# A change to a kernel

A Trainium2 kernel in Tile for eight cores. Each change is traced through the code before it is run; then its result is given, and at the end why.

## The inputs

From the reference program:

~~~python
D_MODEL = 2048
BATCH = 1
SEQ = 256
DEPTH = 1
N_MIXERS = 2
EPS = 1e-6
ML_HEADS = 8
ML_DQK = 128
ML_DV = 256
ML_CHUNK = 64
GATE_CAP = 15.0
SW_HEADS = 32
SW_KV_HEADS = 4
SW_HEAD_DIM = 64
SW_WINDOW = 128
SW_BLOCK = 128
D_FF = 5632
CONV_WIDTH = 3
kernel_name = "hybrid_mlstm_swa_convffn_adaln"
_drawn_inputs = setup_float32
def setup_float32(seed: int = 0) -> dict:
    key = jax.random.key(0)
    ks = jax.random.split(key, 24)
    D, F = D_MODEL, D_FF
    H = ML_HEADS
    ml_in = 2 * H * ML_DQK + 2 * H * ML_DV + 2 * H
    sw_in = (SW_HEADS + 2 * SW_KV_HEADS) * SW_HEAD_DIM
    def nrm(k, shape, scale):
        return jax.random.normal(k, shape, jnp.float32) * scale
    f_bias = jnp.linspace(3.0, 6.0, H, dtype=jnp.float32)
    gate_bias = jnp.concatenate([nrm(ks[4], (H,), 0.1), f_bias + nrm(ks[5], (H,), 0.1)])
    return {
        "x": nrm(ks[0], (BATCH, SEQ, D), 1.0),
        "c": nrm(ks[1], (BATCH, D), 1.0),
        "l0_w_mod": nrm(ks[2], (D, 6 * D), 0.5 * D ** -0.5),
        "l0_b_mod": nrm(ks[3], (6 * D,), 0.01),
        "l0_w_in": nrm(ks[6], (D, ml_in), D ** -0.5),
        "l0_gate_bias": gate_bias,
        "l0_h_norm": 1.0 + nrm(ks[7], (H * ML_DV,), 0.02),
        "l0_w_out": nrm(ks[8], (H * ML_DV, D), (H * ML_DV) ** -0.5),
        "l0_w_up": nrm(ks[9], (D, 2 * F), D ** -0.5),
        "l0_conv_w": nrm(ks[10], (CONV_WIDTH, 2 * F), CONV_WIDTH ** -0.5),
        "l0_conv_b": nrm(ks[11], (2 * F,), 0.01),
        "l0_w_down": nrm(ks[12], (F, D), F ** -0.5),
        "l1_w_mod": nrm(ks[13], (D, 6 * D), 0.5 * D ** -0.5),
        "l1_b_mod": nrm(ks[14], (6 * D,), 0.01),
        "l1_w_qkv": nrm(ks[15], (D, sw_in), D ** -0.5),
        "l1_q_norm": 1.0 + nrm(ks[16], (SW_HEAD_DIM,), 0.02),
        "l1_k_norm": 1.0 + nrm(ks[17], (SW_HEAD_DIM,), 0.02),
        "l1_sinks": nrm(ks[18], (SW_HEADS,), 1.0),
        "l1_w_out": nrm(ks[19], (SW_HEADS * SW_HEAD_DIM, D), (SW_HEADS * SW_HEAD_DIM) ** -0.5),
        "l1_w_up": nrm(ks[20], (D, 2 * F), D ** -0.5),
        "l1_conv_w": nrm(ks[21], (CONV_WIDTH, 2 * F), CONV_WIDTH ** -0.5),
        "l1_conv_b": nrm(ks[22], (2 * F,), 0.01),
        "l1_w_down": nrm(ks[23], (F, D), F ** -0.5),
    }
def setup_float32(seed=0):
    import zlib
    import numpy as np
    out = dict(_drawn_inputs(seed))
    spreads = {}
    factors = {'l0_b_mod': 4.938, 'l0_h_norm': 78.974, 'l0_conv_b': 87.613}
    for name, (base, spread) in spreads.items():
        noise = np.random.default_rng([zlib.crc32(name.encode()), seed]).standard_normal(out[name].shape)
        drawn = base * np.exp(spread * noise) if base else spread * noise
        out[name] = __import__('jax').numpy.asarray(drawn.astype(out[name].dtype))
    for name, factor in factors.items():
        out[name] = (out[name] * factor).astype(out[name].dtype)
    return out
def setup_inputs():
    return {k: jnp.asarray(v).astype(jnp.bfloat16) for k, v in setup_float32(0).items()}
~~~

## The kernel

This version passes the check below. Lines that stand in the diff are not repeated here, as marked.

~~~python
import concourse.bass as bass
import concourse.tile as tile
from concourse import mybir
from concourse.masks import make_identity
BF = mybir.dt.bfloat16
F32 = mybir.dt.float32
ACT = mybir.ActivationFunctionType
ALU = mybir.AluOpType
D = 2048
S = 256
NH = 8
DK = 128
DV = 256
FF = 5632
FC = FF // 8
KT = D // 128
EPS = 1e-6
CAP = 15.0
GROUPS = [list(range(8))]
def input_shard_spec():
    return {}
def kernel(tc, ins, outs):
    nc = tc.nc
    with nc.allow_non_contiguous_dma(reason="per-core column slices"), nc.allow_low_precision(
        reason="bf16 operands"
    ):
        _body(tc, nc, ins, outs[0])
def _body(tc, nc, ins, out):
    x_d = ins["x"]
    w_mod = ins["l0_w_mod"]
    w_in = ins["l0_w_in"]
    w_out = ins["l0_w_out"]
    w_up = ins["l0_w_up"]
    w_down = ins["l0_w_down"]
    pe, act, dve, pool, sp = nc.tensor, nc.scalar, nc.vector, nc.gpsimd, nc.sync
    with (
        tc.sbuf_pool(name="per", bufs=1) as per,
        tc.sbuf_pool(name="wk", bufs=3) as wk,
        tc.sbuf_pool(name="wmp", bufs=3) as wmp,
        tc.psum_pool(name="pm", bufs=5) as pm,
        tc.psum_pool(name="pt", bufs=3) as pt,
    ):
        def P(shape, dt, name):
# ... lines 44 to 78 stand in the diff
                       .rearrange("s (j p) -> s j p", p=128))
        gb = P([128, 2], BF, "gb")
        pool.dma_start(out=gb[:], in_=ins["l0_gate_bias"].rearrange("(a h) -> a h", h=8)[:, bass.ds(pid, 1)]
                       .rearrange("a h -> (a h)").partition_broadcast(128))
        pool.dma_start(out=st[12:14, :], in_=ins["l0_h_norm"][bass.ds(pid * 256, 256)].rearrange("(j p) -> j p", p=128))
        for j in range(4):
            src = (ins["l0_conv_w"][j] if j < 3 else ins["l0_conv_b"]).rearrange("(a f) -> a f", a=2)
# ... lines 86 to 99 stand in the diff
        wqk = win[:, KT * 258:KT * 514].rearrange("p (k a n) -> p k a n", k=KT, a=2)
        wo = win[:, KT * 514:KT * 770].rearrange("p (k n) -> p k n", k=KT)
        wg = P([128, KT, 16], BF, "wg")
        sp.dma_start(out=wg[:], in_=win_v[:, :, 6144:6160])
        pool.tensor_copy(wvg[:, :, 256:258], wg[:].rearrange("p k (a h) -> p k a h", a=2)[:, :, :, bass.ds(pid, 1)]
                         .rearrange("p k a h -> p k (a h)"))
        for k in range(0, KT, 2):
            sp.dma_start(out=wvg[:, k:k + 2, 0:256], in_=win_v[:, k:k + 2, bass.ds(2048 + pid * 256, 256)])
        win_qk = win_v[:, :, 0:2048].rearrange("p k (a n) -> p k a n", a=2)
        for k in range(0, KT, 2):
            for a in range(2):
                sp.dma_start(out=wqk[:, k:k + 2, a, :], in_=win_qk[:, k:k + 2, a, bass.ds(pid * 128, 128)])
        for k in range(0, KT, 2):
            sp.dma_start(out=wo[:, k:k + 2, :], in_=win_v[:, k:k + 2, bass.ds(4096 + pid * 256, 256)])
        xs = P([128, 2, 256], BF, "xs")
        sp.dma_start(out=xs[:], in_=x_d[0].rearrange("(t p) d -> p t d", p=128)[:, :, bass.ds(pid * 256, 256)])
        wout = P([128, KT, 256], BF, "wout")
        wout_v = w_out.rearrange("(k p) n -> p k n", p=128)
# ... lines 118 to 143 stand in the diff
                kw = dict(rearrange=pattern) if rearrange else dict(repeat=pattern)
                cc.remote_dma_broadcast_einops(dst, src, remote_sem=sem, **kw)
                cc.wait_inc(sem, 16, acquire=[dst])
            pc = pt.tile([128, 16], BF, name="pc", tag="t")
            pe.transpose(pc[:], c16[:], idb[0:16, 0:16])
            ce = wk.tile([128, 16], F32, name="ce")
            act.activation(ce[:], pc[:], ACT.Exp, scale=-1.0)
            dve.tensor_scalar(ce[:], ce[:], 1.0, None, ALU.add)
            dve.reciprocal(ce[:], ce[:])
# ... lines 153 to 202 stand in the diff
                    pe.matmul(pv[t][:], hmT[:, k, t * 128:(t + 1) * 128], wvg[:, k, :], start=k == 0, stop=k == KT - 1)
# ... lines 204 to 218 stand in the diff
            dve.tensor_scalar(ge[:], ge[:], 1.0, None, ALU.add)
            dve.reciprocal(ge[:], ge[:])
            gc = P([128, 2, 2], F32, "gc")
            dve.tensor_scalar(gc[:].rearrange("p t c -> p (t c)"), ge[:], 2 * CAP, -CAP, ALU.mult, ALU.add)
            ef = P([128, 2], F32, "ef")
            act.activation(ef[:], gc[:, :, 1], ACT.Exp, scale=-1.0)
            nlf = P([128, 2], F32, "nlf")
            act.activation(nlf[:], ef[:], ACT.Ln, bias=1.0)
            pr = pt.tile([1, 512], F32, name="pr", tag="t")
# ... lines 228 to 239 stand in the diff
            dve.tensor_tensor(emr[:], nF[:], mrow[:], ALU.subtract)
            pcl = pt.tile([128, 4], F32, name="pcl", tag="t")
            for t in range(2):
                pe.transpose(pcl[:, t:t + 1], arow[:, t * 128:(t + 1) * 128], idf[0:1, 0:1])
                pe.transpose(pcl[:, 2 + t:3 + t], emr[:, t * 128:(t + 1) * 128], idf[0:1, 0:1])
            acol = P([128, 2], F32, "acol")
# ... lines 246 to 280 stand in the diff
                    pe.matmul(pn[:], pts[s][:], v1[:, s, :], start=s == 0, stop=s == t)
                rd = wk.tile([128, 1], F32, name="rd")
                dve.tensor_scalar(rd[:], pn[:, 256:257], -1.0, em[:, t:t + 1], ALU.mult, ALU.max)
                dve.tensor_tensor(rd[:], rd[:], pn[:, 256:257], ALU.max)
                dve.reciprocal(rd[:], rd[:])
                jk = wk.tile([128, 256], BF, name="jk")
                ssq = wk.tile([128, 1], F32, name="ssq")
                act.activation(jk[:], pn[:, 0:256], ACT.Square, scale=rd[:], accum_out=ssq[:])
                act.activation(ssq[:], ssq[:], ACT.Ln, scale=1.0 / DV, bias=epst[:])
# ... lines 290 to 363 stand in the diff
                        act.activation(sg[:], acc[ft - 5][:], ACT.Silu)
                        dve.tensor_tensor(aT[t][:, ft - 5, :], sg[:], acc[ft][:], ALU.mult)
                    if ft == 10:
                        sg = wk.tile([128, 128], F32, name="sg")
                        act.activation(sg[64:128, :], ac[0:64, :], ACT.Silu)
                        dve.tensor_tensor(aT[t][64:128, 5, :], sg[64:128, :], ac[64:128, :], ALU.mult)
            part_ = per.tile([128, 2, D], BF, name="part", tag="big8")
            part = [part_[:, t, :] for t in range(2)]
            def down(t):
                for cb in range(4):
                    pd = pm.tile([128, 512], F32, name="pd", tag="m")
                    for k in range(6):
                        pe.matmul(pd[:], aT[t][:, k, :], wd[:, k, cb * 512:(cb + 1) * 512], start=k == 0, stop=k == 5)
                    if cb % 2:
                        act.activation(part[t][:, cb * 512:(cb + 1) * 512], pd[:], ACT.Copy)
                    else:
                        dve.tensor_copy(part[t][:, cb * 512:(cb + 1) * 512], pd[:])
                exchange(ev3[t][:], part[t].rearrange("p (s f) -> p s f", s=8), "R p S f -> S p R f", rearrange=True)
            g2b = P([128, 256], F32, "g2b")
            def final(t):
                pf = pm.tile([128, 256], F32, name="pf", tag="m")
                for r in range(8):
                    pe.matmul(pf[:], idb[:], ev3[t][:, r, :], start=r == 0, stop=r == 7)
                f1 = wk.tile([128, 256], F32, name="f1", bufs=2)
                dve.tensor_tensor(f1[:], pf[:], g2b[:], ALU.mult)
                fin = P([128, 256], BF, f"fin{t}")
# ... lines 390 to 405 stand in the diff
            dve.tensor_copy(g2b[:], pgb[:])
            down(0)
            down(1)
            final(0)
            final(1)
~~~

## The check

Each version is built for the chip and then run in the instruction-level simulator with its race detector on. The run must end, and the outputs must be finite and agree with the reference within bounds. A version can fail by a data race, a semaphore race, a deadlock, NaN or inf, wrong values, a read of memory that it has not written, or a refusal by the build. The simulator fills memory that was never written with NaN and refuses most reads of bytes that still belong to an earlier tile. Tile gives a tile its slot at its first write; tiles of one tag take their slots in the order in which the code first writes them, while other ready work may be reordered; a deadlock over slots is found when the kernel is built.

## Change 1, to the kernel above

~~~diff
--- before.py
+++ after.py
@@ -44,35 +44,30 @@
             return per.tile(shape, dt, name=name)
         ev0 = P([128, 8, 4], F32, "ev0")
         ev1 = [P([128, 8, 2, 128], BF, f"ev1_{h}") for h in range(2)]
-        evs = [P([8, 128], F32, f"evs_{h}") for h in range(2)]
-        ev2 = [P([128, 8, 2, 128 + 2 * h], BF, f"ev2_{h}") for h in range(2)]
+        U0, U1 = 129, 128
+        NU = [2 * U0 + 2, 2 * U1 + 2]
+        ev2 = [P([128, 8, NU[h]], BF, f"ev2_{h}") for h in range(2)]
         ev3 = [P([128, 8, 256], BF, f"ev3_{h}") for h in range(2)]
         ev4 = [P([128, 8, 256], BF, f"ev4_{h}") for h in range(2)]
-        shared = [ev0, *ev1, *evs, *ev2, *ev3, *ev4]
-        idb = P([128, 128], BF, "idb")
-        make_identity(nc, idb[:])
-        idf = P([128, 128], F32, "idf")
-        make_identity(nc, idf[:])
-        onesb = P([128, 1], BF, "onesb")
-        dve.memset(onesb[:], 1.0)
-        onesf = P([8, 128], F32, "onesf")
-        dve.memset(onesf[:], 1.0)
-        negf = P([1, 128], F32, "negf")
-        dve.memset(negf[:], -1.0)
-        orow = P([1, 256], F32, "orow")
-        dve.memset(orow[:], 1.0)
-        epst = P([128, 1], F32, "epst")
-        dve.memset(epst[:], EPS)
-        maskT = P([128, 128], BF, "maskT")
-        dve.memset(maskT[:], 0.0)
-        pool.affine_select(out=maskT[:], in_=maskT[:], compare_op=ALU.is_ge, fill=-30000.0,
-                           base=0, pattern=[[1, 128]], channel_multiplier=-1)
+        shared = [ev0, *ev1, *ev2, *ev3, *ev4]
+        c16 = P([16, 128], BF, "c16")
+        sp.dma_start(out=c16[:], in_=ins["c"][0, :].rearrange("(k p) -> k p", p=128))
+        xr = per.tile([128, 2, D], BF, name="xr", tag="big8")
+        def load_x(t):
+            for h in range(2):
+                sp.dma_start(out=xr[:, t, h * 1024:(h + 1) * 1024], in_=x_d[0, t * 128:(t + 1) * 128, h * 1024:(h + 1) * 1024])
+        load_x(0)
         pid = nc.partition_id(engines=[mybir.EngineType.SP, mybir.EngineType.Pool])
-        c16 = P([16, 128], BF, "c16")
-        act.dma_start(out=c16[:], in_=ins["c"][0, :].rearrange("(k p) -> k p", p=128))
-        xr = per.tile([128, 2, D], BF, name="xr", tag="big8")
-        for t in range(2):
-            sp.dma_start(out=xr[:, t, :], in_=x_d[0, t * 128:(t + 1) * 128, :])
+        act.preload_act_table_set("natural_log_exp_and_others")
+        wmod_v = w_mod.rearrange("(k p) (s n) -> p k s n", p=128, s=6)
+        def load_mod(seg):
+            w = wmp.tile([128, KT, 256], BF, name=f"wm{seg}", tag="wm")
+            for k in range(0, KT, 2):
+                sp.dma_start(out=w[:, k:k + 2, :], in_=wmod_v[:, k:k + 2, seg, bass.ds(pid * 256, 256)])
+            return w
+        wsc1 = load_mod(1)
+        wsh1 = load_mod(0)
+        load_x(1)
         st = P([128, 128], BF, "st")
         pool.memset(st[:], 0.0)
         pool.dma_start(out=st[0:12, :], in_=ins["l0_b_mod"].rearrange("(s n) -> s n", s=6)[:, bass.ds(pid * 256, 256)]
@@ -86,14 +81,6 @@
             r0 = 14 + j * 11
             pool.dma_start(out=st[r0:r0 + 10, :], in_=src[:, bass.ds(pid * FC, 640)].rearrange("a (t p) -> a t p", p=128))
             pool.dma_start(out=st[r0 + 10:r0 + 11, :], in_=src[:, bass.ds(pid * FC + 640, 64)])
-        wmod_v = w_mod.rearrange("(k p) (s n) -> p k s n", p=128, s=6)
-        def load_mod(seg):
-            w = wmp.tile([128, KT, 256], BF, name=f"wm{seg}", tag="wm")
-            for k in range(0, KT, 2):
-                sp.dma_start(out=w[:, k:k + 2, :], in_=wmod_v[:, k:k + 2, seg, bass.ds(pid * 256, 256)])
-            return w
-        wsc1 = load_mod(1)
-        wsh1 = load_mod(0)
         win_v = w_in.rearrange("(k p) n -> p k n", p=128)
         win = per.tile([128, KT * 770], BF, name="win", tag="win")
         wvg = win[:, 0:KT * 258].rearrange("p (k n) -> p k n", k=KT)
@@ -118,26 +105,50 @@
         for k in range(0, KT, 2):
             sp.dma_start(out=wout[:, k:k + 2, :], in_=wout_v[:, k:k + 2, bass.ds(pid * 256, 256)])
         wmg1 = load_mod(2)
+        wsc2 = load_mod(4)
         wsh2 = load_mod(3)
-        wsc2 = load_mod(4)
         wu = P([128, KT, 2, FC], BF, "wu")
         wup_v = w_up.rearrange("(k p) (a n) -> p k a n", p=128, a=2)
         for k in range(KT):
+            sp.dma_start(out=wu[:, k, :, 0:256], in_=wup_v[:, k, :, bass.ds(pid * FC, 256)])
+        for k in range(KT):
             for a in range(2):
-                sp.dma_start(out=wu[:, k, a, :], in_=wup_v[:, k, a, bass.ds(pid * FC, FC)])
-        wux = P([128, KT, 2, 64], BF, "wux")
-        for k in range(0, KT, 4):
-            pool.tensor_copy(wux[:, k:k + 4], wu[:, k:k + 4, :, 640:704])
+                sp.dma_start(out=wu[:, k, a, 256:FC], in_=wup_v[:, k, a, bass.ds(pid * FC + 256, FC - 256)])
         wmg2 = load_mod(5)
         wd = per.tile([128, 6, D], BF, name="wd", tag="win")
-        pool.memset(wd[0:64, 5, :], 0.0)
-        for cb in range(4):
-            for k in range(5):
-                sp.dma_start(out=wd[:, k, cb * 512:(cb + 1) * 512],
-                             in_=w_down[bass.ds(pid * FC + k * 128, 128), cb * 512:(cb + 1) * 512])
-            sp.dma_start(out=wd[64:128, 5, cb * 512:(cb + 1) * 512],
-                         in_=w_down[bass.ds(pid * FC + 640, 64), cb * 512:(cb + 1) * 512])
-        with tc.collective(replica_groups=GROUPS, shared_outs=[b[:] for b in shared], sems=11) as cc:
+        dve.memset(wd[0:64, 5, :], 0.0)
+        for k in [5, 0, 1, 2, 3, 4]:
+            for cb in range(4):
+                if k < 5:
+                    sp.dma_start(out=wd[:, k, cb * 512:(cb + 1) * 512],
+                                 in_=w_down[bass.ds(pid * FC + k * 128, 128), cb * 512:(cb + 1) * 512])
+                elif cb % 2 == 0:
+                    sp.dma_start(out=wd[64:128, 5, cb * 512:(cb + 2) * 512],
+                                 in_=w_down[bass.ds(pid * FC + 640, 64), cb * 512:(cb + 2) * 512])
+        idb = P([128, 128], BF, "idb")
+        make_identity(nc, idb[:])
+        idf = P([128, 128], F32, "idf")
+        make_identity(nc, idf[:])
+        onesb = P([128, 1], BF, "onesb")
+        dve.memset(onesb[:], 1.0)
+        onesf = P([128, 128], F32, "onesf")
+        dve.memset(onesf[:], 1.0)
+        negf = P([1, 128], F32, "negf")
+        dve.memset(negf[:], -1.0)
+        orow = P([1, 256], F32, "orow")
+        dve.memset(orow[:], 1.0)
+        epst = P([128, 1], F32, "epst")
+        dve.memset(epst[:], EPS)
+        maskT = P([128, 128], BF, "maskT")
+        dve.memset(maskT[:], 0.0)
+        pool.affine_select(out=maskT[:], in_=maskT[:], compare_op=ALU.is_ge, fill=-30000.0,
+                           base=0, pattern=[[1, 128]], channel_multiplier=-1)
+        v1 = P([128, 2, 257], BF, "v1")
+        dve.memset(v1[:, :, 256:257], 1.0)
+        aT = [P([128, 6, 128], BF, f"aT{t}") for t in range(2)]
+        for t in range(2):
+            dve.memset(aT[t][0:64, 5, :], 0.0)
+        with tc.collective(replica_groups=GROUPS, shared_outs=[b[:] for b in shared], sems=9) as cc:
             sems = list(cc.sems)
             def exchange(dst, src, pattern, rearrange=False):
                 sem = sems.pop(0)
@@ -153,50 +164,63 @@
             sc = P([128, 16], BF, "sc")
             dve.tensor_tensor(sc[:], ce[:], pc[:], ALU.mult)
             xnT = P([128, KT, S], BF, "xnT")
-            for t in range(2):
-                junk = wk.tile([128, D], BF, name="junk", bufs=1)
-                ss = wk.tile([128, 1], F32, name="ss")
-                act.activation(junk[:], xr[:, t, :], ACT.Square, accum_out=ss[:])
-                act.activation(ss[:], ss[:], ACT.Ln, scale=1.0 / D, bias=epst[:])
-                act.activation(ss[:], ss[:], ACT.Exp, scale=-0.5)
-                xn = xr[:, t, :]
-                dve.tensor_scalar(xn, xn, ss[:], None, ALU.mult)
-                for k in range(0, KT, 4):
-                    px = pt.tile([128, 4, 128], BF, name="px", tag="t")
-                    for i in range(4):
-                        pe.transpose(px[:, i, :], xr[:, t, (k + i) * 128:(k + i + 1) * 128], idb[:])
-                    dve.tensor_copy(xnT[:, k:k + 4, t * 128:(t + 1) * 128], px[:])
+            def stats(t):
+                ss = wk.tile([128, 2], F32, name="ss")
+                for h in range(2):
+                    junk = wk.tile([128, D // 2], BF, name="junk", bufs=1)
+                    act.activation(junk[:], xr[:, t, h * 1024:(h + 1) * 1024], ACT.Square, accum_out=ss[:, h:h + 1])
+                s1 = wk.tile([128, 1], F32, name="s1")
+                dve.tensor_tensor(s1[:], ss[:, 0:1], ss[:, 1:2], ALU.add)
+                act.activation(s1[:], s1[:], ACT.Ln, scale=1.0 / D, bias=epst[:])
+                act.activation(s1[:], s1[:], ACT.Exp, scale=-0.5)
+                for h in range(4):
+                    dve.tensor_scalar(xr[:, t, h * 512:(h + 1) * 512], xr[:, t, h * 512:(h + 1) * 512], s1[:], None, ALU.mult)
+            def trans(t, k):
+                px = pt.tile([128, 4, 128], BF, name="px", tag="t")
+                for i in range(4):
+                    pe.transpose(px[:, i, :], xr[:, t, (k + i) * 128:(k + i + 1) * 128], idb[:])
+                return px
+            stats(0)
+            for k in range(0, KT, 4):
+                px = trans(0, k)
+                dve.tensor_copy(xnT[:, k:k + 4, 0:128], px[:])
             pst = pt.tile([128, 58], BF, name="pst", tag="t")
             pe.transpose(pst[:], st[0:58, :], idb[0:58, 0:58])
             cols = P([128, 58], F32, "cols")
             dve.tensor_copy(cols[:], pst[:])
+            wsum = P([128, 11], F32, "wsum")
+            dve.tensor_tensor(wsum[:], cols[:, 14:25], cols[:, 25:36], ALU.add)
+            dve.tensor_tensor(wsum[:], wsum[:], cols[:, 36:47], ALU.add)
             def bm(seg, j):
                 return cols[:, seg * 2 + j:seg * 2 + j + 1]
             def cw(tap, ft):
                 return cols[:, 14 + tap * 11 + ft:14 + tap * 11 + ft + 1]
             def gemv(w, dst, seg):
-                for j in range(2):
-                    ps = pm.tile([128, 1], F32, name="pg", tag="m")
+                ps = pm.tile([128, 2], F32, name="pg", tag="m")
+                for j in range(2):
                     for k in range(KT):
-                        pe.matmul(ps[:], w[:, k, j * 128:(j + 1) * 128], sc[:, k:k + 1], start=k == 0, stop=k == KT - 1)
-                    plus = 1.0 if seg in (1, 4) else 0.0
-                    dve.tensor_scalar(dst[:, j:j + 1], ps[:], bm(seg, j), plus, ALU.add, ALU.add)
+                        pe.matmul(ps[:, j:j + 1], w[:, k, j * 128:(j + 1) * 128], sc[:, k:k + 1], start=k == 0, stop=k == KT - 1)
+                dve.tensor_tensor(dst, ps[:], cols[:, seg * 2:seg * 2 + 2], ALU.add)
             mine0 = P([128, 4], F32, "mine0")
+            dve.tensor_scalar(cols[:, 2:4], cols[:, 2:4], 1.0, None, ALU.add)
+            dve.tensor_scalar(cols[:, 8:10], cols[:, 8:10], 1.0, None, ALU.add)
             gemv(wsc1, mine0[:, 2:4], 1)
             gemv(wsh1, mine0[:, 0:2], 0)
             exchange(ev0[:], mine0[:], "R p f -> S p R f")
+            stats(1)
             hmT = xnT
-            for k in range(KT):
+            def modulate(dst, src, k, on_act):
                 r, j = k // 2, k % 2
-                if k % 3 == 2:
-                    act.activation(hmT[:, k, :], xnT[:, k, :], ACT.Identity, scale=ev0[:, r, 2 + j:3 + j],
-                                   bias=ev0[:, r, j:j + 1])
+                if on_act:
+                    act.activation(dst, src, ACT.Identity, scale=ev0[:, r, 2 + j:3 + j], bias=ev0[:, r, j:j + 1])
                 else:
-                    dve.tensor_scalar(hmT[:, k, :], xnT[:, k, :], ev0[:, r, 2 + j:3 + j], ev0[:, r, j:j + 1],
-                                      ALU.mult, ALU.add)
+                    dve.tensor_scalar(dst, src, ev0[:, r, 2 + j:3 + j], ev0[:, r, j:j + 1], ALU.mult, ALU.add)
+            for k in range(0, KT, 4):
+                px = trans(1, k)
+                for i in range(4):
+                    modulate(hmT[:, k + i, 0:128], xnT[:, k + i, 0:128], k + i, i == 3)
+                    modulate(hmT[:, k + i, 128:256], px[:, i, :], k + i, i % 2 == 0)
             gq = P([128, 2, 2], F32, "gq")
-            v1 = P([128, 2, 257], BF, "v1")
-            dve.memset(v1[:, :, 256:257], 1.0)
             pv = [pm.tile([128, 258], F32, name=f"pv{t}", tag="m") for t in range(2)]
             for k in range(KT):
                 for t in range(2):
@@ -204,15 +228,6 @@
             for t in range(2):
                 dve.tensor_tensor(gq[:, t, :], pv[t][:, 256:258], gb[:], ALU.add)
                 act.activation(v1[:, t, 0:256], pv[t][:, 0:256], ACT.Copy)
-            qkT = []
-            for a in range(2):
-                pq = pm.tile([128, S], F32, name="pq", tag="m")
-                for k in range(KT):
-                    pe.matmul(pq[:], wqk[:, k, a, :], hmT[:, k, :], start=k == 0, stop=k == KT - 1)
-                qt = P([128, S], BF, f"qk{a}")
-                act.activation(qt[:], pq[:], ACT.Copy, scale=DK ** -0.5 if a else 1.0)
-                qkT.append(qt)
-            qT, kT = qkT
             gf = gq[:].rearrange("p t c -> p (t c)")
             ge = P([128, 4], F32, "ge")
             act.activation(ge[:], gf, ACT.Exp, scale=-2.0 / CAP)
@@ -228,12 +243,10 @@
             for t in range(2):
                 pe.transpose(pr[:, t * 128:(t + 1) * 128], gc[:, t, 0:1], idf[:])
                 pe.transpose(pr[:, 256 + t * 128:256 + (t + 1) * 128], nlf[:, t:t + 1], idf[:])
-            rows = P([1, 512], F32, "rows")
-            dve.tensor_copy(rows[:], pr[:])
             nF = P([1, 256], F32, "nF")
-            dve.tensor_tensor_scan(out=nF[:], data0=orow[:], data1=rows[:, 256:512], initial=0.0, op0=ALU.mult, op1=ALU.add)
+            dve.tensor_tensor_scan(out=nF[:], data0=orow[:], data1=pr[:, 256:512], initial=0.0, op0=ALU.mult, op1=ALU.add)
             arow = P([1, 256], F32, "arow")
-            dve.tensor_tensor(arow[:], rows[:, 0:256], nF[:], ALU.add)
+            dve.tensor_tensor(arow[:], pr[:, 0:256], nF[:], ALU.add)
             mrow = P([1, 256], F32, "mrow")
             dve.tensor_tensor_scan(out=mrow[:], data0=arow[:], data1=arow[:], initial=0.0, op0=ALU.max, op1=ALU.max)
             emr = P([1, 256], F32, "emr")
@@ -246,35 +259,39 @@
             dve.tensor_copy(acol[:], pcl[:, 0:2])
             em = P([128, 2], F32, "em")
             act.activation(em[:], pcl[:, 2:4], ACT.Exp)
-            sgT = P([128, 2, S], BF, "sgT")
-            for j in range(2):
-                po = pm.tile([128, S], F32, name="po", tag="m")
-                for k in range(KT):
-                    pe.matmul(po[:], wo[:, k, j * 128:(j + 1) * 128], hmT[:, k, :], start=k == 0, stop=k == KT - 1)
-                eo = wk.tile([128, S], F32, name="eo")
-                act.activation(eo[:], po[:], ACT.Exp, scale=-1.0)
-                dve.tensor_scalar(eo[:], eo[:], 1.0, None, ALU.add)
-                dve.reciprocal(eo[:], eo[:])
-                dve.tensor_scalar(sgT[:, j, :], eo[:], cols[:, 12 + j:13 + j], None, ALU.mult)
+            dms = {}
+            for t in range(2):
+                for s in range(t + 1):
+                    pdm = pt.tile([128, 128], F32, name="pdm", tag="t")
+                    if s == t:
+                        pe.matmul(pdm[:], idb[:], maskT[:], start=True, stop=False)
+                    pe.matmul(pdm[:], negf[:], mrow[:, t * 128:(t + 1) * 128], start=s != t, stop=True)
+                    dm = P([128, 128], F32, f"dm{t}{s}")
+                    act.activation(dm[:], pdm[:], ACT.Exp, bias=acol[:, s:s + 1])
+                    dms[t, s] = dm
+            pq = [pm.tile([128, S], F32, name=f"pq{a}", tag="m") for a in range(2)]
+            for k in range(0, KT, 2):
+                for a in range(2):
+                    for i in range(2):
+                        pe.matmul(pq[a][:], wqk[:, k + i, a, :], hmT[:, k + i, :], start=k + i == 0, stop=k + i == KT - 1)
+            qT = P([128, S], BF, "qT")
+            kT = P([128, S], BF, "kT")
+            act.activation(qT[:], pq[0][:], ACT.Copy)
+            dve.tensor_scalar(kT[:], pq[1][:], DK ** -0.5, None, ALU.mult)
             xsT = P([128, 2, S], BF, "xsT")
             pxs = pt.tile([128, 2, S], BF, name="pxs", tag="t")
             for j in range(2):
                 for t in range(2):
                     pe.transpose(pxs[:, j, t * 128:(t + 1) * 128], xs[:, t, j * 128:(j + 1) * 128], idb[:])
             dve.tensor_copy(xsT[:], pxs[:])
+            heads = {}
             def mlstm(t):
                 pts = []
                 for s in range(t + 1):
                     psc = pm.tile([128, 128], F32, name="psc", tag="m")
                     pe.matmul(psc[:], kT[:, s * 128:(s + 1) * 128], qT[:, t * 128:(t + 1) * 128], start=True, stop=True)
-                    pdm = pt.tile([128, 128], F32, name="pdm", tag="t")
-                    if s == t:
-                        pe.matmul(pdm[:], idb[:], maskT[:], start=True, stop=False)
-                    pe.matmul(pdm[:], negf[:], mrow[:, t * 128:(t + 1) * 128], start=s != t, stop=True)
-                    dm = wk.tile([128, 128], F32, name="dm")
-                    act.activation(dm[:], pdm[:], ACT.Exp, bias=acol[:, s:s + 1])
                     ptl = wk.tile([128, 128], BF, name="ptl")
-                    dve.tensor_tensor(ptl[:], dm[:], psc[:], ALU.mult)
+                    dve.tensor_tensor(ptl[:], dms[t, s][:], psc[:], ALU.mult)
                     pts.append(ptl)
                 pn = pm.tile([128, 257], F32, name="pn", tag="m")
                 for s in range(t + 1):
@@ -290,74 +307,114 @@
                 act.activation(ssq[:], ssq[:], ACT.Exp, scale=-0.5)
                 og = wk.tile([128, 256], BF, name="og")
                 dve.tensor_scalar(og[:], pn[:, 0:256], rd[:], ssq[:], ALU.mult, ALU.mult)
+                heads[t] = og
+            sgT = P([128, 2, S], BF, "sgT")
+            def emit(t):
                 pog = pt.tile([128, 2, 128], BF, name="pog", tag="t")
                 for j in range(2):
-                    pe.transpose(pog[:, j, :], og[:, j * 128:(j + 1) * 128], idb[:])
+                    pe.transpose(pog[:, j, :], heads[t][:, j * 128:(j + 1) * 128], idb[:])
                 o1 = P([128, 2, 128], BF, f"o1_{t}")
                 dve.tensor_tensor(o1[:], pog[:], sgT[:, :, t * 128:(t + 1) * 128], ALU.mult)
                 exchange(ev1[t][:], o1[:], "R p j f -> S p R j f")
+            mlstm(0)
+            po = [pm.tile([128, S], F32, name=f"po{j}", tag="m") for j in range(2)]
+            for k in range(KT):
+                for j in range(2):
+                    pe.matmul(po[j][:], wo[:, k, j * 128:(j + 1) * 128], hmT[:, k, :], start=k == 0, stop=k == KT - 1)
+            mlstm(1)
+            for j in range(2):
+                eo = wk.tile([128, S], F32, name="eo")
+                act.activation(eo[:], po[j][:], ACT.Exp, scale=-1.0)
+                act.activation(eo[:], eo[:], ACT.Ln, bias=1.0)
+                act.activation(eo[:], eo[:], ACT.Exp, scale=-1.0)
+                dve.tensor_scalar(sgT[:, j, :], eo[:], cols[:, 12 + j:13 + j], None, ALU.mult)
+            emit(0)
+            emit(1)
             g1 = P([128, 2], F32, "g1")
-            m2 = P([128, 4], F32, "m2")
+            sc2 = P([128, 2], F32, "sc2")
             g2 = P([128, 2], F32, "g2")
+            gemv(wmg1, g1[:], 2)
+            gemv(wsc2, sc2[:], 4)
             x1T = [P([128, 2, 128], F32, f"x1T{t}") for t in range(2)]
-            hf = [P([128, 2, 128 + 2 * t], BF, f"hf{t}") for t in range(2)]
+            hf = [P([128, NU[t]], BF, f"hf{t}") for t in range(2)]
             x1 = [P([128, 256], F32, f"x1_{t}") for t in range(2)]
+            gemv(wsh2, hf[0][:, 0:2 * U0].rearrange("p (j n) -> p j n", j=2)[:, :, 128:129].rearrange("p j n -> p (j n)"), 3)
             def attn_out(t):
+                u = [U0, U1][t]
                 py = pm.tile([128, 2, 128], F32, name="py", tag="m")
                 for j in range(2):
                     for k in range(KT):
                         pe.matmul(py[:, j, :], wout[:, k, j * 128:(j + 1) * 128], ev1[t][:, k // 2, k % 2, :],
                                   start=k == 0, stop=k == KT - 1)
+                sq = wk.tile([128, 2, 128], BF, name="sq")
+                prs = pt.tile([128, 1], F32, name="prs", tag="t")
                 for j in range(2):
                     dve.scalar_tensor_tensor(x1T[t][:, j, :], py[:, j, :], g1[:, j:j + 1],
                                              xsT[:, j, t * 128:(t + 1) * 128], ALU.mult, ALU.add)
-                sq = wk.tile([128, 2, 128], BF, name="sq")
-                act.activation(sq[:], x1T[t][:], ACT.Square)
-                prs = pt.tile([1, 128], F32, name="prs", tag="t")
-                for j in range(2):
-                    pe.matmul(prs[:], onesb[:], sq[:, j, :], start=j == 0, stop=j == 1)
-                rs = P([1, 128], F32, f"rs{t}")
-                dve.tensor_copy(rs[:], prs[:])
-                exchange(evs[t][:], rs[:], "R p f -> S (R p) f")
-                prb = pt.tile([128, 128], F32, name="prb", tag="t")
-                pe.matmul(prb[:], onesf[:], evs[t][:], start=True, stop=True)
-                rb = wk.tile([128, 128], F32, name="rb")
-                act.activation(rb[:], prb[:], ACT.Ln, scale=1.0 / D, bias=epst[:])
-                act.activation(rb[:], rb[:], ACT.Exp, scale=-0.5)
-                o = 2 * t
-                if t:
-                    dve.tensor_copy(hf[1][:, :, 0:2], hf[0][:, :, 126:128])
-                for j in range(2):
-                    z = wk.tile([128, 128], F32, name="z")
-                    dve.tensor_tensor(z[:], x1T[t][:, j, :], rb[:], ALU.mult)
-                    dve.tensor_scalar(hf[t][:, j, o:o + 128], z[:], m2[:, 2 + j:3 + j], m2[:, j:j + 1], ALU.mult, ALU.add)
-                exchange(ev2[t][:], hf[t][:], "R p j f -> S p R j f")
+                    act.activation(sq[:, j, :], x1T[t][:, j, :], ACT.Square)
+                    dve.tensor_scalar(hf[t][:, j * u:j * u + 128], x1T[t][:, j, :], sc2[:, j:j + 1], None, ALU.mult)
+                for j in range(2):
+                    pe.matmul(prs[:], sq[:, j, :], onesb[:], start=j == 0, stop=j == 1)
+                dve.tensor_copy(hf[t][:, 2 * u:2 * u + 1], prs[:])
+                dve.tensor_tensor(hf[t][:, 2 * u + 1:2 * u + 2], prs[:], hf[t][:, 2 * u:2 * u + 1], ALU.subtract)
+                exchange(ev2[t][:], hf[t][:], "R p f -> S p R f")
+            def residual(t):
                 pxx = pt.tile([128, 256], F32, name="pxx", tag="t")
                 for j in range(2):
                     pe.transpose(pxx[:, j * 128:(j + 1) * 128], x1T[t][:, j, :], idf[:])
                 act.activation(x1[t][:], pxx[:], ACT.Copy)
-            aT = [P([128, 6, 128], BF, f"aT{t}") for t in range(2)]
-            for t in range(2):
-                pool.memset(aT[t][0:64, 5, :], 0.0)
-            def up(t):
-                o = 2 * t
+            rb = [P([128, 128], F32, f"rb{t}") for t in range(2)]
+            def rstd(t):
+                u = [U0, U1][t]
+                tot = wk.tile([128, 1], F32, name="tot")
+                dve.reduce_sum(tot[:], ev2[t][:, :, 2 * u:2 * u + 2], axis=mybir.AxisListType.XY)
+                if t == 0:
+                    act.activation(tot[:], tot[:], ACT.Ln, scale=1.0 / D, bias=epst[:])
+                    act.activation(tot[:], tot[:], ACT.Exp, scale=-0.5)
+                    y = tot
+                else:
+                    I32 = mybir.dt.int32
+                    v = wk.tile([128, 1], F32, name="nv")
+                    dve.tensor_scalar(v[:], tot[:], 1.0 / D, EPS, ALU.mult, ALU.add)
+                    y = wk.tile([128, 1], F32, name="ny")
+                    sh = wk.tile([128, 1], I32, name="nsh")
+                    dve.tensor_scalar(sh[:], v[:].bitcast(I32), 1, None, ALU.logical_shift_right)
+                    dve.tensor_scalar(y[:].bitcast(I32), sh[:], -1, 0x5F3759DF, ALU.mult, ALU.add)
+                    w = wk.tile([128, 1], F32, name="nw")
+                    for _ in range(3):
+                        dve.tensor_tensor(w[:], y[:], y[:], ALU.mult)
+                        dve.tensor_scalar(w[:], w[:], v[:], -0.5, ALU.mult, ALU.mult)
+                        dve.scalar_tensor_tensor(y[:], w[:], 1.5, y[:], ALU.add, ALU.mult)
+                dg = wk.tile([128, 128], F32, name="dg")
+                dve.tensor_scalar(dg[:], idf[:], y[:], None, ALU.mult)
+                prb = pt.tile([128, 128], F32, name="prb", tag="t")
+                pe.matmul(prb[:], onesf[:], dg[:], start=True, stop=True)
+                act.activation(rb[t][:], prb[:], ACT.Copy)
+            wux = P([128, KT, 2, 64], BF, "wux")
+            zz = [P([128, 2 + S], BF, f"zz{ft}") for ft in range(11)]
+            bs = P([128, 11], F32, "bs")
+            def up(t, fts):
+                u = [U0, U1][t]
                 acc = {}
-                for ft in [0, 5, 1, 6, 2, 7, 3, 8, 4, 9, 10]:
-                    pu = pm.tile([128, 128 + o], F32, name="pu", tag="m")
+                for ft in fts:
+                    pu = pm.tile([128, u], F32, name="pu", tag="m")
                     for k in range(KT):
                         if ft < 10:
                             a, i = ft // 5, ft % 5
                             w = wu[:, k, a, i * 128:(i + 1) * 128]
                         else:
                             w = wux[:, k].rearrange("p a n -> p (a n)")
-                        pe.matmul(pu[:], w, ev2[t][:, k // 2, k % 2, :], start=k == 0, stop=k == KT - 1)
+                        pe.matmul(pu[:], w, ev2[t][:, k // 2, (k % 2) * u:(k % 2) * u + u], start=k == 0, stop=k == KT - 1)
+                    z = zz[ft]
+                    o = t * 128
+                    if t == 0:
+                        dve.tensor_scalar(z[:, 0:2], pu[:, 128:129].to_broadcast([128, 2]), -1.0, None, ALU.mult)
+                        dve.tensor_scalar(bs[:, ft:ft + 1], pu[:, 128:129], wsum[:, ft:ft + 1], cw(3, ft), ALU.mult, ALU.add)
+                    dve.tensor_tensor(z[:, 2 + o:130 + o], pu[:, 0:128], rb[t][:], ALU.mult)
                     ac = wk.tile([128, 128], F32, name="ac", bufs=6)
-                    act.activation(ac[:], pu[:, o:o + 128], ACT.Identity, scale=cw(2, ft), bias=cw(3, ft))
+                    act.activation(ac[:], z[:, 2 + o:130 + o], ACT.Identity, scale=cw(2, ft), bias=bs[:, ft:ft + 1])
                     for tap in (1, 0):
-                        d = 2 - tap
-                        lo = d if t == 0 else 0
-                        dve.scalar_tensor_tensor(ac[:, lo:128], pu[:, o + lo - d:o + 128 - d], cw(tap, ft),
-                                                 ac[:, lo:128], ALU.mult, ALU.add)
+                        dve.scalar_tensor_tensor(ac[:], z[:, tap + o:tap + o + 128], cw(tap, ft), ac[:], ALU.mult, ALU.add)
                     acc[ft] = ac
                     if 5 <= ft < 10:
                         sg = wk.tile([128, 128], F32, name="sg")
@@ -390,16 +447,20 @@
                 dve.tensor_tensor(fin[:], f1[:], x1[t][:], ALU.add)
                 exchange(ev4[t][:], fin[:], "R p f -> S p R f")
                 sp.dma_start(out=out[0, t * 128:(t + 1) * 128, :], in_=ev4[t][:].rearrange("p r f -> p (r f)"))
-            mlstm(0)
-            mlstm(1)
-            gemv(wmg1, g1, 2)
-            gemv(wsh2, m2[:, 0:2], 3)
-            gemv(wsc2, m2[:, 2:4], 4)
             attn_out(0)
             attn_out(1)
-            up(0)
-            up(1)
-            gemv(wmg2, g2, 5)
+            rstd(0)
+            residual(0)
+            residual(1)
+            act.preload_act_table_set("silu_and_others")
+            up(0, [0, 5, 1, 6])
+            rstd(1)
+            up(1, [0, 5, 1, 6])
+            for k in range(0, KT, 4):
+                dve.tensor_copy(wux[:, k:k + 4], wu[:, k:k + 4, :, 640:704])
+            up(0, [2, 7, 3, 8, 4, 9, 10])
+            up(1, [2, 7, 3, 8, 4, 9, 10])
+            gemv(wmg2, g2[:], 5)
             pgb = pt.tile([128, 256], F32, name="pgb", tag="t")
             for j in range(2):
                 pe.matmul(pgb[:, j * 128:(j + 1) * 128], g2[:, j:j + 1].to_broadcast([128, 128]), idf[:], start=True, stop=True)
~~~

### Trace

1. The diff, hunk by hunk.
 - Shared buffers: `evs` goes; `ev2` becomes `[128, 8, NU[h]]`, NU = [260, 258]. `c16` and `xr` loads move to SP, ahead of `pid`. An activation table is preloaded.
 - `wsc2` is loaded before `wsh2` (tag `wm`, 3 slots). `wu` is loaded in two column parts. The `wd` memset moves from Pool to DVE, its k=5 DMA covers two `cb`. Constants move later; `onesf` grows to 128 rows; `sems=11` becomes 9.
 - `stats`/`trans` split the norm; token tile 1 is modulated straight from PSUM `px`; `gemv` uses one `[128, 2]` PSUM tile; `cols` gets +1 in place; `wsum` is new.
 - `rows` goes, the `nF` scan and `arow` read `pr`; `dms`, `pq`, `po`, `heads` are re-ordered.
 - `attn_out` sends unnormalised rows plus a hi/lo sum of squares; `rstd`, `zz`, `bs` and `up(t, fts)` take over the norm and the conv history.

2. Exchange count. `sems.pop(0)` runs for ev0 (1), ev1 (2), ev2 (2), ev3 (2), ev4 (2): 9 pops against `sems=9`. `shared` holds 1+2+2+2+2 = 9 buffers, each received into once. The removed `evs` exchange took its own wait with it, and no remaining line reads `evs`.

3. Does the `wd` memset on DVE block the DVE work that frees `win`? `dve.memset(wd[0:64, 5, :], 0.0)` is the first write of a one-slot tag whose earlier tile `win` is read by `pv`, `pq` and `po` matmuls, and those need DVE modulation. In strict program order that would be a cycle. But slots are given at the first write, and other ready work may be ordered ahead of an instruction that lacks a slot. Nothing in `win`'s use needs `wd`: `wd` is read only in `down`. Tag order win, wd is kept, so the memset can be placed after the last `po` matmul. No cycle of dependencies exists.

4. Tag `wm`. Loads come as segments 1, 0, 2, 4, 3, 5; the gemvs as 1, 0, 2, 4, 3, 5. Load four needs segment 1 free, load five segment 0, load six segment 2. Use and load order agree. The swap of `wsc2`/`wsh2` is matched by the swap of gemvs.

5. PSUM slots in `pm` (5). In first-write order: pg, pg, pv0, pv1, pq0, pq1, psc, pn, po0, po1, psc, psc, pn. While `mlstm(1)` runs, `po0` and `po1` stay live until `eo`; three further slots serve two `psc` and one `pn`, exactly 5. The next gemv tile needs a freed one, and `psc` frees at `ptl`. In `pt` (3 slots) `pr` lives until `arow`, `pcl` until `em`, each `pdm` only until its Exp. `og` needs two of three `wk` slots. This closes.

6. `gemv` with two groups in one bank. j=0 runs start to stop over 16 k, then j=1 starts at column 1. The Trainium skill (PSUM) says the first matmul's flag clears bits and not data, so column 0 stays; the groups are never open together. `tensor_tensor` reads PSUM `ps` and SBUF `cols`, one PSUM input.

7. The +1. `cols[:, 2:4]` and `cols[:, 8:10]` are seg 1 and seg 4. `wsum` reads 14..46, `bm` columns elsewhere are not touched. Only gemvs 1 and 4 read the altered columns.

8. Scan from PSUM. `data0=orow` is in SBUF, `data1=pr[:, 256:512]` in PSUM; `arow` takes `pr` and `nF`. One PSUM input each, partition 0, legal by the PSUM page.

9. Are all bytes of `hf` written before the send? hf[0], u=129: columns 0..127 and 129..256 from `x1T`, 128 and 257 from `gemv(wsh2, ...)`, 258 and 259 from `prs`: 260. hf[1], u=128: 0..255, then 256, 257: 258. The view `[:, :, 128:129]` has j step 129 and n of size 1; `wg`'s `"p k a h -> p k (a h)"` merges the same kind of pair (step 8, size 1).

10. Sum of squares. `pe.matmul(prs[:], sq[:, j, :], onesb[:])` gives [128 tokens, 1]. Hi is bf16 of it, lo the rest. `reduce_sum` over `ev2[t][:, :, 2u:2u+2]` adds 8×2 values per token in fp32 output. `dg` = diag(y); `onesf`ᵀ·`dg` puts y of token n in column n on all 128 partitions, which is why `onesf` has 128 rows.

11. Newton for t=1. The shift is a lone bit operation on an int32 view. Then `sh * -1 + 0x5F3759DF` runs in fp32, by the VectorE page exact only below 2^24. Magnitudes near 1.1e9 round to 64 or 128 units out of 2^23 per binade: about 1e-5 relative in the seed. The seed is already off by percents; three steps of y(1.5 − 0.5·v·y²) bring it to fp32 level. The result stays below 2^31. Immediate handling in the shift is not shown beyond the skill's raw-bit note; an integer 1 is supplied.

12. Conv algebra. up(h) = rb·W(x·sc2) + W·shift. `z` holds the first term; `bs` = shiftup·(w0+w1+w2) + conv bias. Left pads must contribute zero: `z[:, 0:2]` = −shiftup, cancelling within bf16 rounding. For t=0 taps 1, 0 read 1..128 and 0..127; for t=1, 129..256 and 128..255. Width 258; `z[:, 128:130]` was written by `up(0)` for every ft before `up(1)` with the same ft. `bs` likewise.

13. `up` order. Lists [0,5,1,6] and [2,7,3,8,4,9,10] cover all 11, each ft−5 within its own call. The first list reads `wu` columns 0..255 only. `wux` is copied before ft=10. `ac` has 6 slots against at most two unpaired values. `aT` rows 0..63 of block 5 are zeroed by DVE before.

14. `wd` k=5: cb 0 and 2 cover 0..1023 and 1024..2047, rows 64..127; rows 0..63 memset. Blocks 0..4 take all four cb. Complete.

15. Modulation. ev0 arrives before any `modulate`; tile 0 is rewritten in place with equal ranges, tile 1 written once from `px`. ACT and DVE share a `px` bank, which Tile orders. `xr` halves are scaled in 4×512 before transposes.

16. Space: `zz` adds about 6 KB; `rows`, half `junk`, `evs`, `z` and `rs` remove about as much. Growth is small.

17. Weighing: the riskiest new access is the DVE memset of `wd`, closed by slot allocation at first write with no dependency back from `win`'s readers; next the integer seed, closed by its refinement. No fault was found; the forecast is that the version passes.

Verdict before the run: it passes the check (chance of passing: 80 in 100).

### Result

The version passed the check.

## Why change 1 passed

A near version produced NaN or inf:

~~~text
concourse.bass_interp.WorkerFailure: Worker process crashed during simulation: 2 (exit code 1), 6 (exit code 1), 7 (exit code 1), 8 (exit code 1)
Worker 2 raised bass_rust.NonfiniteError: hf0_844 has 1 nan elements, 0.0030048076923076925%
(The other workers' errors are in this exception's `raised`, and on stderr.)
~~~

From that version to this one:

~~~diff
--- before.py
+++ after.py
@@ -356,5 +356,6 @@
                 for j in range(2):
                     pe.matmul(prs[:], sq[:, j, :], onesb[:], start=j == 0, stop=j == 1)
-                dve.tensor_copy(hf[t][:, 2 * u:2 * u + 2].bitcast(F32), prs[:])
+                dve.tensor_copy(hf[t][:, 2 * u:2 * u + 1], prs[:])
+                dve.tensor_tensor(hf[t][:, 2 * u + 1:2 * u + 2], prs[:], hf[t][:, 2 * u:2 * u + 1], ALU.subtract)
                 exchange(ev2[t][:], hf[t][:], "R p f -> S p R f")
             def residual(t):
@@ -367,5 +368,5 @@
                 u = [U0, U1][t]
                 tot = wk.tile([128, 1], F32, name="tot")
-                dve.reduce_sum(tot[:], ev2[t][:, :, 2 * u:2 * u + 2].bitcast(F32).rearrange("p r o -> p (r o)"), axis=mybir.AxisListType.X)
+                dve.reduce_sum(tot[:], ev2[t][:, :, 2 * u:2 * u + 2], axis=mybir.AxisListType.XY)
                 if t == 0:
                     act.activation(tot[:], tot[:], ACT.Ln, scale=1.0 / D, bias=epst[:])
~~~

The place most likely to break was the sum of squares carried inside the bf16 row. `hf` and `ev2` are BF tiles. This version writes column 2u with `dve.tensor_copy(hf[t][:, 2 * u:2 * u + 1], prs[:])` and column 2u+1 with `tensor_tensor(..., ALU.subtract)`, so both are ordinary bf16 numbers, a rounded sum and its remainder. `reduce_sum` over `XY` adds them back in fp32.

The near version wrote one fp32 through `.bitcast(F32)` into those two columns. The message says `hf0_844 has 1 nan elements, 0.0030048076923076925%`. That is 1 in 33280, and 128 × 260 = 33280, so the check counted `hf0` as bf16 elements. A finite fp32 sum has a high half that is a sane bf16, but its low half is arbitrary mantissa bits. Whenever those bits 14 to 7 are all ones the half reads as NaN or inf, about once in 256, or 0.5 per core over 128 tokens. Workers 2, 6, 7 and 8 failed. The message does not name the column, but the repair changes only how columns 258 and 259 of `hf[0]` and the matching pair of `hf[1]` are written and summed, and it passed.

The message fits the rule: an operand is tested in the dtype of the view through which it is read, whatever view wrote it, and the exchange reads `hf[t][:]` without a bitcast, as bf16. On a chip the copied bytes would likely be harmless; not run.

The trace in hindsight. One statement is false, and the verdict does not rest on it: step 1 says that the `c16` and `xr` loads move to SP, ahead of `pid`, but the `xr` loads were on SP already, only `c16` changes queue, and `load_x(1)` stands after `pid`. The other steps hold. Steps 9 and 10 covered the deciding lines: "Hi is bf16 of it, lo the rest", with all 260 and 258 columns written. They did not ask why the sum is split, so the non-finite risk of raw fp32 bits in a BF tile was never raised, and step 17 named the `wd` memset as the riskiest access instead. The pass settles step 3's slot question, which is decided when the kernel is built, and, for the simulator, step 11's open remark on the shift immediate, which rested on an unshown handling. Step 16's totals are estimates: `zz` is 11 × 258 × 2 = 5676 bytes per partition.

To carry over. When a change packs fp32 data into a bf16 tile and an instruction or a DMA reads it through a bf16 view, check whether each 16-bit half is a finite bf16 number, since the simulator judges each read in the dtype of its view; splitting into a rounded value and a remainder keeps both halves finite.
